# A change to a kernel

A Trainium2 kernel in Tile. Each change is traced through the code before it is run; then its result is given, and at the end why.

## The inputs

From the reference program:

~~~python
D_MODEL = 1024
BATCH = 1
SEQ = 1024
DEPTH = 1
DEC_BATCH = 8
DEC_SEQ = 1
PAST_LEN = 1024
PAGE_SIZE = 128
N_MEM = 256
NSA_HEADS = 8
NSA_KV_HEADS = 2
NSA_GROUP = NSA_HEADS // NSA_KV_HEADS
HEAD_DIM = 64
CMP_BLOCK = 32
CMP_STRIDE = 16
SEL_BLOCK = 64
SEL_TOP = 16
WINDOW = 512
Q_BLOCK = 128
N_KV_SLOTS = 4
FORCE_BONUS = 1e4
GLA_HEADS = 4
GLA_DK = 64
GLA_DV = 128
GLA_GATE_RANK = 16
GLA_GATE_TAU = 16.0
GLA_CHUNK = 64
X_HEADS = 4
X_HEAD_DIM = 128
N_BUCKETS = 32
MAX_DISTANCE = 128
D_FF = 2816
CONV_W = 3
N_BRANCH = 3
EPS = 1e-6
NEG_INF = -1e30
TINY = 1e-30
NSA_QW = NSA_HEADS * HEAD_DIM
NSA_KVW = 6 * NSA_KV_HEADS * HEAD_DIM
NSA_GW = 3 * NSA_HEADS
GLA_KW = GLA_HEADS * GLA_DK
GLA_VW = GLA_HEADS * GLA_DV
X_W = X_HEADS * X_HEAD_DIM
IN_SIZES = (NSA_QW, NSA_KVW, NSA_GW, GLA_KW, GLA_KW, GLA_VW, GLA_GATE_RANK, GLA_VW, X_W, N_BRANCH * D_MODEL)
D_IN = sum(IN_SIZES)
kernel_name = 'nsa_gla_memory_hybrid_step'
~~~

## The kernel

This version passes the check below. Parts that the changes do not touch are left out, as marked.

~~~python
from contextlib import ExitStack
import numpy as np
import concourse.bass as bass
import concourse.tile as tile
from concourse import mybir
FT = mybir.dt.float32
FR = mybir.dt.float32r
I32 = mybir.dt.int32
AF = mybir.ActivationFunctionType
OP = mybir.AluOpType
AX = mybir.AxisListType
PSUM = bass.MemoryType.PSUM
DRAM = bass.MemoryType.DRAM
P = 128
D = 1024
S = 1024
NB = 8
NT = S + NB
CHS = ((0, 384), (384, 768), (768, NT))
# ... lines 20 to 27 left out
NEG = -1e30
# ... lines 29 to 46 left out
def _const_tables():
# ... lines 48 to 51 left out
    f["edge"] = np.where(p[None, :] > p[:, None], 0.0, NEG)
# ... lines 53 to 76 left out
    big = np.concatenate([np.asarray(a, np.float32) for a in f.values()], 1)
# ... lines 78 to 93 left out
    oh = np.concatenate([dec, cx, near, far], 1)
    return big, off, oh
_BIG, _OFF, _OH = _const_tables()
O_CX, O_NEAR, O_FAR = SW, SW + 2032, SW + 2032 + 383
N_OH = _OH.shape[1]
def body(ctx, tc, A):
    nc = tc.nc
    V, SC, G, PE, SY = nc.vector, nc.scalar, nc.gpsimd, nc.tensor, nc.sync
    def pool(name, side=None):
        return tc.tile_pool(name=name, bufs=1, side=side, reuse_waits="tile")
    cp = ctx.enter_context(pool("cp"))
    wp = ctx.enter_context(pool("wp"))
    dp = ctx.enter_context(tc.tile_pool(name="dp", bufs=1, space=DRAM))
    pd = ctx.enter_context(tc.tile_pool(name="pd", bufs=2, space=PSUM))
    pt = ctx.enter_context(tc.tile_pool(name="pt", bufs=2, space=PSUM))
    ps = ctx.enter_context(tc.tile_pool(name="ps", bufs=3, space=PSUM))
    po = ctx.enter_context(tc.tile_pool(name="po", bufs=1, space=PSUM))
    def bank_d():
        return pd.tile([P, 512], FT, name="bd")
    def bank_t():
        return pt.tile([P, 512], FT, name="bt")
    def bank_s():
        return ps.tile([P, 512], FT, name="bs")
# ... lines 117 to 123 stand in the diff
    ident = C("id")
    def tr(out, in_):
        k, m = in_.shape
        if m > 64:
            PE.transpose(out, in_, ident[:k, :k])
        else:
            PE.matmul(out, in_, ident[:k, :k], start=True, stop=True)
    def skew(n, *stages):
        for i in range(n + max(lag for lag, _ in stages)):
            for lag, f in stages:
                if 0 <= i - lag < n:
                    f(i - lag)
    flip = [0]
    def copy(out, in_):
        flip[0] ^= 1
        if flip[0]:
            SC.activation(out, in_, AF.Copy)
        else:
            V.tensor_copy(out, in_)
    def pcopy(out, in_):
        G.tensor_scalar(out, in_, 1.0, 0.0, op0=OP.mult, op1=OP.add)
    def rstd_of(pl, ss, n, dim):
        v = pl.tile([P, n], FT, name=f"rv{n}", bufs=3)
        r = pl.tile([P, n], FT, name=f"rr{n}", bufs=3)
        k = ss.shape[0]
        V.tensor_scalar(v[:k], ss, 1.0 / dim, EPS, op0=OP.mult, op1=OP.add)
        G.tensor_tensor(r[:k], v[:k], C("mhalf")[:k, :n], op=OP.pow)
        return r
    def split(hi, lo, src):
        SC.activation(hi, src, AF.Copy)
        V.tensor_tensor(lo, src, hi.bitcast(FT), op=OP.subtract)
    def weights(kt, fill):
        raw = wp.tile([P, 1024], FT, name="wraw", bufs=3)
        hi = wp.tile([P, 1024], FR, name="whi", bufs=2)
        lo = wp.tile([P, 1024], FR, name="wlo", bufs=2)
        fill(raw.rearrange("p (k m) -> p k m", m=P)[:, :kt])
        n = kt * P
        split(hi[:, :n], lo[:, :n], raw[:, :n])
        return hi.rearrange("p (k m) -> p k m", m=P), lo.rearrange("p (k m) -> p k m", m=P)
    def mm3(out, w, ah, al, kt):
        n, last = 0, 3 * kt - 1
        for k in range(kt):
            for a, b in ((w[0], ah), (w[0], al), (w[1], ah)):
                PE.matmul(out, a[:, k], b(k), start=n == 0, stop=n == last)
                n += 1
    def dense(kt, fill, ah, al, evac, chunks=(0, 1, 2), bank=None):
        w = weights(kt, fill)
        for c in chunks:
            c0, c1 = CHS[c]
            b = (bank or bank_d)()
            cs = slice(c0, c1)
            mm3(b[:, :c1 - c0], w, lambda k: ah(k)[:, cs], lambda k: al(k)[:, cs], kt)
            evac(c, cs, b[:, :c1 - c0])
    def dense_cm(jobs, ah, al):
        ws = [weights(8, fill) for fill, _ in jobs]
        for c, (c0, c1) in enumerate(CHS):
            for w, (_, evac) in zip(ws, jobs):
                b = bank_d()[:, :c1 - c0]
                mm3(b, w, lambda k: ah(k)[:, c0:c1], lambda k: al(k)[:, c0:c1], 8)
                evac(c, slice(c0, c1), b)
    def colfill(wap, c0):
        v = wap.rearrange("(k p) m -> p k m", p=P)
        return lambda raw: SY.dma_start(raw, v[:, :, c0:c0 + P])
    def bcast(pl, name, ap, n):
# ... lines 188 to 206 stand in the diff
        ss = pl.tile([P, n], FT, name=f"ss{tag}", bufs=2)
        V.tensor_reduce(ss[:k], sq[:k].rearrange("p (a d) -> p a d", d=d), axis=AX.X, op=OP.add)
        return rstd_of(pl, ss[:k], n, d)
    gates = cp.tile([P, 9, 24], FT, name="gates")
    odec = cp.tile([P, 3, 4, NB], FT, name="odec")
    bfar = cp.tile([P, 8], FT, name="bfar")
    gqb = cp.tile([P, 64], FT, name="gqb")
    gkb = cp.tile([P, 3, 64], FT, name="gkb")
    pec = cp.tile([64, 2], FT, name="pec")
    gsm = cp.tile([P, 6, NB], FT, name="gsm")
    d_dbias = dp.tile([8, SW], FT, name="d_dbias")
    d_cx = dp.tile([8, 8, 2032], FT, name="d_cx")
    d_near = dp.tile([8, P, 383], FT, name="d_near")
    d_win = dp.tile([S, 256], FT, name="d_win")
    d_q = dp.tile([S, 512], FT, name="d_q")
    d_dec = dp.tile([NB, 1280], FT, name="d_dec")
    d_lr = dp.tile([16, NT], FT, name="d_lr")
    d_z = dp.tile([16 * P, NT], FT, name="d_z")
    d_g = dp.tile([24 * P, NT], FT, name="d_g")
    d_o = [dp.tile([512, S], FT, name=f"d_o{i}") for i in range(3)]
    d_v = dp.tile([NB, 512], FT, name="d_v")
    d_x1 = dp.tile([NT, D], FT, name="d_x1")
    xsrc = A["x_prompt"].rearrange("b (i p) d -> (b i) p d", p=P)
    xdec = A["x_sample"].rearrange("b t d -> (b t) d")
# ... lines 231 to 238 left out
    h_hi = hp.tile([P, 8, NT], FR, name="h_hi")
    h_lo = hp.tile([P, 8, NT], FR, name="h_lo")
    w1 = hp.tile([P, 2, 8, 2, 64], FT, name="w1")
    w2 = hp.tile([64, 2, 64], FT, name="w2")
    hh = lambda k: h_hi[:, k]
    hl = lambda k: h_lo[:, k]
    def fill_steps():
        def raw_copy(scale=1.0):
            return lambda o, b: SC.activation(o, b, AF.Copy, scale=scale)
        def silu2(o, b):
            SC.activation(o, b, AF.Tanh, scale=0.5)
            V.scalar_tensor_tensor(o, o, 1.0, b, op0=OP.add, op1=OP.mult)
        jobs = []
        row = 0
        for c0, n, fn in ((C_XQ, 4, raw_copy()), (C_GQ, 2, raw_copy(0.125)), (C_GK, 2, raw_copy()),
                          (C_GV, 4, raw_copy()), (C_R, 4, silu2)):
            for i in range(n):
                jobs.append((c0 + i * P, d_z, row, fn))
                row += 1
        for i in [br * 8 + m for br in (2, 1, 0) for m in range(8)]:
            jobs.append((C_M + i * P, d_g, i, lambda o, x: SC.activation(o, x, AF.Tanh, scale=0.5)))
        ws = weights(8, colfill(A["w_in"], jobs[0][0]))
        for n, (c0, dst, row, fn) in enumerate(jobs):
            w = ws
            for c, (t0, t1) in enumerate(CHS):
                b = bank_d()[:, :t1 - t0]
                for k in range(8):
                    for x, (wi, act) in enumerate(((0, h_hi), (0, h_lo), (1, h_hi))):
                        PE.matmul(b, w[wi][:, k], act[:, k, t0:t1], start=k == 0 and x == 0, stop=k == 7 and x == 2)
                    if k in (2, 5):
                        yield
                if c == 0 and n + 1 < len(jobs):
                    ws = weights(8, colfill(A["w_in"], jobs[n + 1][0]))
                st = hp.tile([P, CW], FT, name="st", bufs=4)[:, :t1 - t0]
                fn(st, b)
                SY.dma_start(dst[row * P:(row + 1) * P, t0:t1], st)
                yield
    fg = fill_steps()
    def tick(n=1):
        for _ in range(n):
            next(fg, None)
# ... lines 280 to 310 stand in the diff
    def cmp_weights(pl):
        pn = pl.tile([32, P], FT, name="pen")
        for s, nm in enumerate("kv"):
            src = A[f"cmp_{nm}_w1"]
            for r in range(2):
                SY.dma_start(w1[:, s, :, r], bass.AP(tensor=src.tensor, offset=r * 65536,
                                                     ap=[[64, P], [8192, 8], [1, 64]]))
            SY.dma_start(w2[:, s], A[f"cmp_{nm}_w2"])
            SY.dma_start(pn[16 * s:16 * s + 16],
                         A[f"cmp_{nm}_pe"].rearrange("(a j) d -> a (j d)", j=2))
        V.tensor_scalar(w2, w2, 0.5, None, op0=OP.mult)
        b = bank_t()
        tr(b[:, :32], pn)
        pe = pl.tile([P, 32], FT, name="pe")
        V.tensor_copy(pe, b[:, :32])
        b = bank_s()
        for s in range(2):
            for r in range(2):
                for jp in range(8):
                    PE.matmul(b[:1, s * 64:(s + 1) * 64], pe[:, s * 16 + r * 8 + jp:s * 16 + r * 8 + jp + 1], w1[:, s, jp, r],
                              start=r == 0 and jp == 0, stop=r == 1 and jp == 7)
        pr = pl.tile([1, P], FT, name="per")
        V.tensor_copy(pr, b[:1, :P])
        b = bank_t()
        for s in range(2):
            tr(b[:64, s:s + 1], pr[:, s * 64:(s + 1) * 64])
        V.tensor_copy(pec, b[:64, :2])
    def mem_kv():
        with pool("xa") as xa:
            gxk = bcast(xa, "gxk", A["g_x_k"], P)
            gmem = bcast(xa, "gmem", A["g_mem"], D)
            mt_hi = xa.tile([P, 8, 256], FR, name="mt_hi")
            mt_lo = xa.tile([P, 8, 256], FR, name="mt_lo")
            mkv = xa.tile([P, 2, D], FT, name="mkv")
            for i in range(2):
                xt = mkv[:, i]
                SY.dma_start(xt, A["mem_prompt"].rearrange("b (i p) d -> (b i) p d", p=P)[i])
                norm_block(xa, xt, P, gmem, mt_hi, mt_lo, i * P)
            wv = A["w_mem_kv"].rearrange("(k p) m -> p k m", p=P)
            for half in range(2):
                mb = [bank_s(), bank_s()]
                for kk in range(4):
                    raw = wp.tile([P, 1024], FT, name="wraw", bufs=3)
                    hi = wp.tile([P, 1024], FR, name="whi", bufs=2)
                    lo = wp.tile([P, 1024], FR, name="wlo", bufs=2)
                    SY.dma_start(raw.rearrange("p (k m) -> p k m", k=2),
                                 wv[:, 2 * kk:2 * kk + 2, half * 512:(half + 1) * 512])
                    split(hi, lo, raw)
                    for i in range(2):
                        for k2 in range(2):
                            k = 2 * kk + k2
                            for x, (aa, ww) in enumerate(((mt_hi, hi), (mt_lo, hi), (mt_hi, lo))):
                                PE.matmul(mb[i], aa[:, k, i * P:(i + 1) * P], ww[:, k2 * 512:(k2 + 1) * 512],
                                          start=k == 0 and x == 0, stop=k == 7 and x == 2)
                for i in range(2):
                    if half == 1:
                        SC.activation(mkv[:, i, 512:], mb[i], AF.Copy)
# ... lines 368 to 374 left out
    def kvjob(i):
        return colfill(A["w_in"], C_KV + i * P), lambda c, cs, b: SC.activation(kvT[i][:, cs], b, AF.Copy)
    dense_cm([kvjob(0), kvjob(1)], hh, hl)
    for i in range(2, 6):
        fill, evac = kvjob(i)
        dense(8, fill, hh, hl, evac)
    mem_kv()
    qT = [ap_.tile([P, NT], FT, name=f"qT{i}") for i in range(4)]
    for g in range(4):
        def qfill(raw, g=g):
            for kv in range(2):
                h = kv * 4 + g
                SY.dma_start(raw[:, :, kv * 64:kv * 64 + 64], w_in[:, :, h * 64:h * 64 + 64])
        dense(8, qfill, hh, hl, lambda c, cs, b, g=g: SC.activation(qT[g][:, cs], b, AF.Copy))
    smT = ap_.tile([P, NT], FT, name="smT")
    def small(raw):
        V.memset(raw, 0.0)
        SY.dma_start(raw[:, :, 0:24], w_in[:, :, C_G:C_G + 24])
        SY.dma_start(raw[:, :, 32:48], w_in[:, :, C_LR:C_LR + 16])
    dense(8, small, hh, hl, lambda c, cs, b: SC.activation(smT[:, cs], b, AF.Copy))
# ... lines 395 to 398 left out
    def nat_turn(i):
        k = P if i < 8 else NB
        ts = slice(i * P, i * P + k)
        b1, b2, bq = bank_t(), bank_t(), bank_s()
        row = atx.tile([P, 768], FT, name="krow", bufs=4)
        qn = atx.tile([P, 512], FT, name="qn", bufs=4)
        for s in range(4):
            tr(b1[:k, s * P:(s + 1) * P], kvT[s][:, ts])
        SC.activation(row[:k, :512], b1[:k], AF.Copy)
        tick()
        for g in range(4):
            tr(bq[:k, g * P:(g + 1) * P], qT[g][:, ts])
        SC.activation(qn[:k], bq[:k], AF.Copy)
        tick()
        for s in range(2):
            tr(b2[:k, s * P:(s + 1) * P], kvT[4 + s][:, ts])
        SC.activation(row[:k, 512:], b2[:k, :256], AF.Copy)
        bg = bank_s()
        PE.matmul(bg[:k, :24], smT[:24, ts], ident[:24, :24], start=True, stop=True)
# ... lines 418 to 428 left out
        V.tensor_reduce(ss[:k], sq[:k].rearrange("p (a d) -> p a d", d=64), axis=AX.X, op=OP.add)
        nat[i] = row, qn, rstd_of(atx, ss[:k], 12, 64), vs
        for v, g in zip(vs, (gqb[:k, None].to_broadcast([k, 8, 64]), gkb[:k, 1:2].to_broadcast([k, 2, 64]),
                             gkb[:k, 2:3].to_broadcast([k, 2, 64]))):
            V.tensor_tensor(v, v, g, op=OP.mult)
    def nat_norm(i):
        k = P if i < 8 else NB
        ts = slice(i * P, i * P + k)
        row, qn, r, vs = nat.pop(i)
        V.tensor_scalar(gates[:k, i], gates[:k, i], 1.0, 0.5, op0=OP.add, op1=OP.mult)
# ... lines 439 to 453 left out
    def compress(pl, X, k):
        hb = bank_s()
        hv = hb[:, :4 * k].rearrange("p (a c) -> p a c", c=k)
        xT = {}
        def turn(n):
            s, kv, jh = n // 4, n // 2 % 2, n % 2
            Xs = X(s, kv, jh)
            b = bank_t()
            bvw = b[:, :4 * k].rearrange("p (a c) -> p a c", c=k)
            for a in range(4):
                tr(bvw[:, a], Xs[:k, a * P:(a + 1) * P])
            t = xT[n] = pl.tile([P, 4, P], FT, name="xT", bufs=4)
            copy(t[:, :, :k], bvw)
            tick()
        def mult(n):
            s, kv, jh = n // 4, n // 2 % 2, n % 2
            for j in range(4):
                PE.matmul(hv[:, 2 * s + kv], w1[:, s, 4 * jh + j].rearrange("p r e -> p (r e)"), xT[n][:, j, :k],
                          start=jh == 0 and j == 0, stop=jh == 1 and j == 3)
        skew(8, (0, turn), (1, mult))
        up = pl.tile([64, 4, P], FT, name="cup", bufs=1)
        hid = pl.tile([64, 4, P], FT, name="chid", bufs=1)
        SC.activation(up[:, :, :k], hv[64:128], AF.Copy)
        V.memset(hid[:, :, k - 1:k], 0.0)
        V.tensor_tensor(hid[:, :, :k - 1], hv[0:64, :, :k - 1], up[:, :, 1:k], op=OP.add)
        for s in range(2):
            V.tensor_scalar(hid[:, 2 * s:2 * s + 2, :k], hid[:, 2 * s:2 * s + 2, :k], pec[:, s:s + 1], None, op0=OP.add)
        hx, ux = hid[:, :, :k], up[:, :, :k]
        SC.activation(ux, hx, AF.Square)
        V.tensor_scalar(ux, ux, 0.044715, 1.0, op0=OP.mult, op1=OP.add)
        V.tensor_tensor(ux, ux, hx, op=OP.mult)
        SC.activation(ux, ux, AF.Tanh, scale=0.7978845608028654)
        V.scalar_tensor_tensor(hx, ux, 1.0, hx, op0=OP.add, op1=OP.mult)
        tick(2)
        ob = bank_s()
        for s in range(2):
            for kv in range(2):
                o = (2 * s + kv) * 64
                PE.matmul(ob[:k, o:o + 64], hid[:, 2 * s + kv, :k], w2[:, s], start=True, stop=True)
        r = rstd_heads(pl, "c", ob[:k, :128], k, 2, 64)
        kc = pl.tile([P, 128], FT, name="kc", bufs=1)
        for kv in range(2):
            V.scalar_tensor_tensor(kc[:k, kv * 64:kv * 64 + 64], ob[:k, kv * 64:kv * 64 + 64], r[:k, kv:kv + 1],
                                   gkb[:k, 0], op0=OP.mult, op1=OP.mult)
        return kc, ob[:k, 128:256]
    def branch_in(m0, br, ot):
        for h in range(4):
            of = m0.tile([P, NT], FT, name="of", bufs=2)
            SY.dma_start(of[:, :S], d_o[br][h * P:(h + 1) * P])
            V.tensor_copy(of[:, S:], odec[:, br, h])
            split(ot[:, h], ot[:, 4 + h], of)
    def nsa():
# ... lines 506 to 552 left out
        groups = [(qb, gp) for qb in range(8) for gp in range(2)]
# ... lines 554 to 584 left out
    def nsa_q(npl, qb, gp, bufs=2):
# ... lines 586 to 595 left out
    def nsa_scores(st, npl, ring, kT, kcT, vS, vc2, nb_, cbi, ebi):
# ... lines 597 to 612 left out
        def segment(i, kaps, ops, cnt):
            bank = (bank_s, bank_d)[flip[0]]()
# ... lines 615 to 636 left out
        T = nk * P
        cut = [0, T] if T <= 512 else [0, min(512, T - 256), T]
        u0 = (7 - qb) * 8
        for i in range(4):
# ... lines 641 to 645 left out
            def sel(c0, c1, i=i, kv=kv, cnt=cnt, far=far, nbh=nbh):
                if c0 == 0:
                    st["S"][i] = ring.tile([P, T], FT, name="s_s")
# ... lines 649 to 740 left out
    def nsa_decode(dn):
# ... lines 742 to 753 left out
        R = 32
        bias = dn.tile([R, SW], FT, name="dbias")
        SY.dma_start(bias, bass.AP(tensor=d_dbias.tensor, offset=d_dbias.offset, ap=[[0, 4], [SW, 8], [1, SW]]))
        b = bank_t()
        bv = b[:, :32].rearrange("p (g b) -> p g b", b=NB)
        for g in range(4):
            tr(bv[:, g], qd[:, g * P:(g + 1) * P])
        qz = dn.tile([P, 4, 2, R], FT, name="dqz")
# ... lines 762 to 918 left out
    def xatt():
        with pool("xk", side="right") as xk:
# ... lines 921 to 939 left out
            with pool("xb", side="right") as xa:
# ... lines 941 to 972 left out
                def score(n):
                    i, hf = divmod(n, 2)
                    b = bank_s()
                    for x in range(2):
                        h = 2 * hf + x
                        o = b[:, x * 256:(x + 1) * 256]
                        for n_, (q_, k_) in enumerate(((xq_hi, mk_hi), (xq_hi, mk_lo), (xq_lo, mk_hi))):
                            PE.matmul(o, q_[:, h, i * P:(i + 1) * P], k_[:, h], start=n_ == 0, stop=n_ == 2)
# ... lines 981 to 983 left out
                    V.tensor_tensor(nm, mx, xr[:, 0:32].rearrange("p (h i) -> p i h", h=4)[:, i, 2 * hf:2 * hf + 2],
# ... lines 985 to 987 left out
                    for x in range(2):
                        h = 2 * hf + x
# ... lines 990 to 995 left out
                def turn(n):
                    tb = bank_t()
                    for x in range(2):
                        for m in range(2):
                            tr(tb[:, (2 * x + m) * P:(2 * x + m + 1) * P], prs[n][:, x, m * P:(m + 1) * P])
                    pT = pts[n] = xa.tile([P, 2, 2, P], FT, name="xpT", bufs=3)
                    copy(pT.rearrange("p x m t -> p (x m t)"), tb)
                def mult(n):
                    i, hf = divmod(n, 2)
                    if hf == 0:
                        obs[i] = bank_o()
                    for x in range(2):
                        h = 2 * hf + x
                        for m in range(2):
                            PE.matmul(obs[i][:, h * P:(h + 1) * P], mkv[:, m, 512 + h * P:512 + (h + 1) * P],
                                      pts[n][:, x, m], start=m == 0, stop=m == 1)
                    if hf:
                        ot = xa.tile([P, 512], FT, name="xot", bufs=2)
                        copy(ot, obs[i])
# ... lines 1015 to 1017 left out
            with pool("xd", side="right") as xd:
                xm = C("xd").rearrange("p (b c) -> p b c", c=32)[:, None].to_broadcast([P, 4, NB, 32])
                qz = xd.tile([P, 4, NB, 32], FT, name="xqz")
                V.tensor_tensor(qz, xm, xqd[:, :, :, None].to_broadcast([P, 4, NB, 32]), op=OP.mult)
# ... lines 1022 to 1025 left out
                def turn(b):
# ... lines 1027 to 1030 left out
                    for m in range(2):
                        tb = bank_t()
                        for h in range(4):
                            tr(tb[:, h * P:(h + 1) * P], kk[:, m, h * P:(h + 1) * P])
                        copy(kTt[:, :, m], tb.rearrange("p (h t) -> p h t", t=P))
                        tick(T_XD)
                def mult(b):
                    for h in range(4):
                        PE.matmul(sb[32 * h:32 * h + 32, :256], qz[:, h, b], kTs[b][:, h].rearrange("p m t -> p (m t)"),
# ... lines 1040 to 1051 left out
                for m in range(2):
                    tb = bank_t()
                    tr(tb[:, :P], pr[:, m * P:(m + 1) * P])
# ... lines 1055 to 1058 left out
                for b in range(NB):
                    for m in range(2):
                        for h in range(4):
                            PE.matmul(ob[32 * h:32 * h + 32, :P], pz[:, m, h, b], vv[:, b, m, h * P:(h + 1) * P],
                                      start=b == 0 and m == 0, stop=b == NB - 1 and m == 1)
                on = xd.tile([P, P], FT, name="dxo")
                copy(on, ob[:, :P])
                tick()
                tb = bank_t()
                tr(tb[:, :P], on)
                V.tensor_copy(odec[:, 2], tb[:, :P].rearrange("p (h c) -> p h c", c=32)[:, :, :NB])
    def gla():
        with pool("gp", side="right") as gpl:
# ... lines 1072 to 1078 left out
            rT = gpl.tile([P, 4, NT], FT, name="rT")
            la = gpl.tile([P, 2, NT], FT, name="la")
            qg = gpl.tile([P, 2, NT], FT, name="qg")
            kg = gpl.tile([P, 2, NT], FT, name="kg")
# ... lines 1083 to 1085 left out
            for a in range(2):
                for c0, c1 in CHS:
                    b = bank_s()
                    PE.matmul(b[:, :c1 - c0], wg[:, a * P:(a + 1) * P], lrT[:, c0:c1], start=True, stop=True)
                    SC.activation(zb[:, a, c0:c1], b[:, :c1 - c0], AF.Identity, bias=bg[:, a:a + 1])
# ... lines 1091 to 1101 left out
            for i in range(4):
                SY.dma_start(rT[:, i], d_z[(12 + i) * P:(13 + i) * P])
                for t in range(2):
# ... lines 1105 to 1108 left out
                    b = bank_t()
                    for j in range(4):
                        tr(b[:, j * P:(j + 1) * P], vT[:, j * P:(j + 1) * P])
                    copy(vn[:, 4 * t:4 * t + 4, i * P:(i + 1) * P], b.rearrange("p (j e) -> p j e", e=P))
                b = bank_t()
                tr(b[:NB, :P], vT[:, 512:520])
                copy(vdec[:NB, i * P:(i + 1) * P], b[:NB, :P])
            SY.dma_start(d_v, vdec[:NB])
            V.tensor_copy(gsm[:, 0:2], la[:, :, S:])
            V.tensor_copy(gsm[:, 2:4], qg[:, :, S:])
            V.tensor_copy(gsm[:, 4:6], kg[:, :, S:])
# ... lines 1120 to 1123 left out
            for a in range(2):
                for c in range(8):
                    V.tensor_tensor_scan(la[:, a, c * P:(c + 1) * P], ones, la[:, a, c * P:(c + 1) * P], 0.0,
                                         op0=OP.mult, op1=OP.add)
                SC.activation(elast[:, a], la[:, a, :S].rearrange("p (c t) -> p c t", t=P)[:, :, P - 1], AF.Exp)
            qz_ = []
            for i in range(4):
                t = gpl.tile([P, 2, 320], FT, name=f"qz{i}_")
                V.memset(t, 0.0)
                qz_.append(t)
            pre, mid = {}, {}
            def prep(c):
                ws = pre[c] = []
                for a in range(2):
# ... lines 1138 to 1154 left out
                    ws.append(w)
                    G.tensor_tensor(w[:, :P], kk, e1[:, 1], op=OP.mult)
                    G.tensor_tensor(w[:, P:2 * P], kk, e1[:, 3], op=OP.mult)
                    qz = qz_[2 * (c % 2) + a]
                    for h2 in range(2):
                        hs = slice(h2 * 64, h2 * 64 + 64)
                        V.tensor_tensor(qz[hs, h2, 0:128], qq[hs], e1[hs, 0], op=OP.mult)
                        G.tensor_tensor(qz[hs, h2, 128:256], qq[hs], e1[hs, 2], op=OP.mult)
                        V.tensor_tensor(qz[hs, h2, 256:320], qq[hs, 64:], e1[hs, 4, 64:], op=OP.mult)
                    V.tensor_tensor(w[:, 256:], kk[:, :64], e1[:, 4, :64], op=OP.mult)
            def pair(c):
                ab = bank_s()
                kt_ = gpl.tile([P, 2, P], FT, name="kt_", bufs=2)
                tb = bank_t()
                for a in range(2):
                    tr(tb[:, a * P:(a + 1) * P], pre[c][a][:, P:256])
# ... lines 1171 to 1181 stand in the diff
                tick(T_GLA)
                ub = bank_o()
                for a in range(2):
                    for h2 in range(2):
                        PE.matmul(ub[h2 * 64:h2 * 64 + 64, a * P:(a + 1) * P], kt_[:, a, h2 * 64:h2 * 64 + 64],
                                  vn[:, c, (2 * a + h2) * P:(2 * a + h2 + 1) * P], start=True, stop=True)
                ob = bank_s()
                for h in range(4):
                    a, h2 = divmod(h, 2)
                    PE.matmul(ob[:, h * P:(h + 1) * P], att[:, h], vn[:, c, h * P:(h + 1) * P], start=True, stop=c == 0)
                    if c:
                        PE.matmul(ob[:, h * P:(h + 1) * P], qz_[2 * (c % 2) + a][:, h2, 128:256], Sst[:, a],
                                  start=False, stop=True)
                for a in range(2):
                    if c == 0:
                        V.tensor_copy(Sst[:, a], ub[:, a * P:(a + 1) * P])
                    else:
                        V.scalar_tensor_tensor(Sst[:, a], Sst[:, a], elast[:, a, c:c + 1], ub[:, a * P:(a + 1) * P],
                                               op0=OP.mult, op1=OP.add)
# ... lines 1201 to 1205 left out
            def turn(c):
                on = mid[c]
                tb = bank_t()
                for h in range(4):
                    tr(tb[:, h * P:(h + 1) * P], on[:, h * P:(h + 1) * P])
# ... lines 1211 to 1217 left out
        with pool("gdl", side="right") as gdl:
# ... lines 1219 to 1222 left out
            SY.dma_start(rd, d_z[12 * P:16 * P].rearrange("(h p) t -> p h t", p=P)[:, :, S:])
# ... lines 1224 to 1228 left out
            qz = gdl.tile([P, 2, NB, 32], FT, name="gqz")
            V.memset(qz, 0.0)
            for b in range(NB):
                for a in range(2):
                    for h2 in range(2):
                        hs = slice(h2 * 64, h2 * 64 + 64)
                        col = (b // 4) * 4 + 2 * a + h2
                        V.tensor_copy(qz[hs, a, b, col:col + 1], gsm[hs, 2 + a, b:b + 1])
            ob = bank_o()
            for b in range(NB):
                vb = gdl.tile([P, 2, P], FT, name="vb", bufs=2)
                for h2 in range(2):
                    SY.dma_start(vb[h2 * 64:h2 * 64 + 64],
                                 bass.AP(tensor=d_v.tensor, offset=d_v.offset + b * 512 + h2 * P,
                                         ap=[[0, 64], [256, 2], [1, P]]))
                for a in range(2):
                    V.tensor_scalar(sd[:, b, a], sd[:, b, a], ed[:, a, b:b + 1], None, op0=OP.mult)
                    V.scalar_tensor_tensor(sd[:, b, a], vb[:, a], gsm[:, 4 + a, b:b + 1], sd[:, b, a],
                                           op0=OP.mult, op1=OP.add)
# ... lines 1248 to 1250 left out
                    PE.matmul(ob[r0:r0 + 32, :P], qz[:, a, b], sd[:, b, a], start=b < 4 and a == 0,
# ... lines 1252 to 1258 left out
            tb = bank_t()
            tr(tb[:, :P], on)
# ... lines 1261 to 1264 left out
    with pool("dn", side="right") as dn:
# ... lines 1266 to 1269 left out
    fq = ctx.enter_context(pool("fq", side="right"))
    with pool("mo") as mo:
        acc = mo.tile([P, 8, NT], FT, name="acc")
        for n, (br, wname) in enumerate(((2, "w_x_out"), (1, "w_gla_out"), (0, "w_nsa_out"))):
            if n == 1:
                ot = fq.tile([P, 8, NT], FR, name="m_lo")
            elif n == 2:
                ot = m0.tile([P, 8, NT], FR, name="oo")
                m_hi = fq.tile([P, 8, NT], FR, name="m_hi")
                m_lo = fq.tile([P, 8, NT], FR, name="m_lo")
            if n:
                branch_in(m0, br, ot)
            for m in range(8):
                tg = mo.tile([P, NT], FT, name="tg", bufs=2)
                SY.dma_start(tg, d_g[(br * 8 + m) * P:(br * 8 + m + 1) * P])
                def wfill(raw, m=m, br=br, wname=wname):
                    if br:
                        SY.dma_start(raw, A[wname].rearrange("(k p) m -> p k m", p=P)[:, :, m * P:(m + 1) * P])
                    else:
                        v = A[wname].rearrange("(k g d) m -> k d g m", k=2, d=64)
                        for kv in range(2):
                            SY.dma_start(raw[kv * 64:kv * 64 + 64], v[kv, :, :, m * P:(m + 1) * P])
                def mevac(c, cs, b, m=m, n=n, tg=tg):
                    if n == 0:
                        V.scalar_tensor_tensor(acc[:, m, cs], tg[:, cs], 1.0, b, op0=OP.add, op1=OP.mult)
                        return
                    tmp = mo.tile([P, CW], FT, name="mtmp", bufs=2)[:, :b.shape[-1]]
                    V.scalar_tensor_tensor(tmp, tg[:, cs], 1.0, b, op0=OP.add, op1=OP.mult)
                    if n == 1:
                        G.tensor_tensor(acc[:, m, cs], acc[:, m, cs], tmp, op=OP.add)
                        return
                    V.tensor_tensor(tmp, acc[:, m, cs], tmp, op=OP.add)
                    SC.activation(m_hi[:, m, cs], tmp, AF.Copy, scale=0.5)
                    V.scalar_tensor_tensor(m_lo[:, m, cs], tmp, 0.5, m_hi[:, m, cs].bitcast(FT),
                                           op0=OP.mult, op1=OP.subtract)
                dense(4, wfill, lambda k: ot[:, k], lambda k: ot[:, 4 + k], mevac)
    mctx.close()
    f_hi, f_lo = m_hi, m_lo
    with pool("wo") as wo:
        w_o = A["w_o"].rearrange("(k p) m -> k p m", p=P)
        oh_, ol_ = [], []
        for k in range(8):
            raw = wp.tile([P, 1024], FT, name="wraw", bufs=3)
            SY.dma_start(raw, w_o[k])
            oh_.append(wo.tile([P, D], FR, name=f"oh{k}"))
# ... lines 1315 to 1320 stand in the diff
            xt = wo.tile([P, D], FT, name="x2", bufs=3)
            SY.dma_start(xt[:k], xsrc[i] if i < 8 else xdec)
            for hf in range(2):
                cs = slice(hf * 512, (hf + 1) * 512)
                b = bank_s()
                n = 0
                for j in range(8):
                    for a_, w_ in ((m_hi, oh_), (m_lo, oh_), (m_hi, ol_)):
# ... lines 1329 to 1336 stand in the diff
    fp = ctx.enter_context(pool("fp"))
    with pool("fs", side="right") as fs:
        cwn = fs.tile([4 * FT_N, P], FT, name="cwn")
        SY.dma_start(cwn[:3 * FT_N], A["conv_w"].rearrange("w (f p) -> (w f) p", p=P))
        SY.dma_start(cwn[3 * FT_N:], A["conv_b"].rearrange("(f p) -> f p", p=P))
        b = bank_t()
        tr(b[:, :4 * FT_N], cwn)
        V.tensor_copy(cwt.rearrange("p w f -> p (w f)"), b[:, :4 * FT_N])
        b = bank_t()
        for f0 in range(0, FT_N, 8):
            n = min(8, FT_N - f0)
            scn = fs.tile([16, 8 * P], FT, name="scn")
            SY.dma_start(scn[:, :n * P], A["state_conv"].rearrange("b t f -> (b t) f")[:, f0 * P:(f0 + n) * P])
            for f in range(n):
                tr(b[:, (f0 + f) * 16:(f0 + f + 1) * 16], scn[:, f * P:(f + 1) * P])
        V.tensor_copy(scT.rearrange("p f t -> p (f t)"), b[:, :FT_N * 16])
    SY.dma_start(A["conv_s"][:, 0], A["state_conv"][:, 1])
    sizes = (3, 3, 3, 3, 3, 3, 2, 2)
    groups = [list(range(sum(sizes[:g]), sum(sizes[:g + 1]))) for g in range(len(sizes))]
    assert groups[-1][-1] == FT_N - 1
    yacc = fp.tile([P, 8, NT], FT, name="yacc")
# ... lines 1358 to 1365 stand in the diff
            dv = gx_[:, 2 + S:].rearrange("p (b x) -> p b x", x=3)
            V.tensor_copy(dv[:, :, 0:2], scT[:, f].rearrange("p (b t) -> p b t", t=2))
            def gevac(c, cs, b, gx_=gx_, dv=dv):
                n = b.shape[-1] - (NB if c == 2 else 0)
                SC.activation(gx_[:, 2 + cs.start:2 + cs.start + n], b[:, :n], AF.Copy)
                if c == 2:
                    V.tensor_copy(dv[:, :, 2], b[:, n:])
            dense(8, colfill(A["w_up"], FF + f * P), fh, fl, gevac)
            V.tensor_copy(gl[:, f, 0:2], gx_[:, S:S + 2])
            V.tensor_copy(gl[:, f, 2:10], dv[:, :, 2])
            cv = fp.tile([P, GW], FT, name="cv", bufs=2)
            n = GW - 2
            G.tensor_scalar(cv[:, :n], gx_[:, :n], cwt[:, 0, f:f + 1], cwt[:, 3, f:f + 1], op0=OP.mult, op1=OP.add)
            V.scalar_tensor_tensor(cv[:, :n], gx_[:, 1:n + 1], cwt[:, 1, f:f + 1], cv[:, :n], op0=OP.mult, op1=OP.add)
            V.scalar_tensor_tensor(cv[:, :n], gx_[:, 2:n + 2], cwt[:, 2, f:f + 1], cv[:, :n], op0=OP.mult, op1=OP.add)
            SC.activation(cv[:, :n], cv[:, :n], AF.Gelu_apprx_tanh)
            a_hi = fp.tile([P, NT], FR, name="a_hi", bufs=5)
            a_lo = fp.tile([P, NT], FR, name="a_lo", bufs=5)
            cvd = cv[:, 2 + S:2 + S + 24].rearrange("p (b x) -> p b x", x=3)[:, :, 0]
            def uevac(c, cs, b, cv=cv, cvd=cvd, a_hi=a_hi, a_lo=a_lo):
                w = b.shape[-1]
                n = w - (NB if c == 2 else 0)
                t = fp.tile([P, CW], FT, name="au", bufs=2)
                V.tensor_tensor(t[:, :n], cv[:, cs.start:cs.start + n], b[:, :n], op=OP.mult)
                if c == 2:
                    V.tensor_tensor(t[:, n:w], cvd, b[:, n:], op=OP.mult)
# ... lines 1392 to 1455 stand in the diff
        "g_x_k", "w_nsa_out", "w_gla_out", "w_x_out", "w_o", "g_ffn", "w_up", "conv_w", "conv_b", "w_down"]
_OUTS = [("y_p", (1, 1024, 1024)), ("y_s", (8, 1, 1024)), ("rows_p", (1, 1024, 4, 2, 64)),
         ("win_p", (1, 512, 2, 2, 64)), ("gla_p", (1, 4, 64, 128)), ("conv_p", (1, 2, 2816)),
         ("mem_kv_p", (1, 256, 2, 4, 128)), ("rows_s", (8, 1, 4, 2, 64)), ("win_s", (8, 512, 2, 2, 64)),
         ("gla_s", (8, 4, 64, 128)), ("conv_s", (8, 2, 2816))]
def build(inputs):
    import concourse.bacc as bacc
    nc = bacc.Bacc("TRN2", target_bir_lowering=False, num_devices=1)
    arrays = {n: np.ascontiguousarray(inputs[n]) for n in _INS}
    arrays["big"], arrays["oh"] = _BIG, _OH
    A = {}
    for n, a in arrays.items():
        A[n] = nc.dram_tensor(f"in_{n}", a.shape, mybir.dt.from_np(a.dtype), kind="ExternalInput").ap()
    for n, shape in _OUTS:
        A[n] = nc.dram_tensor(f"out_{n}", shape, FT, kind="ExternalOutput").ap()
# ... lines 1471 to 1479 left out
~~~

## The check

Each version is built for the chip and then run in the instruction-level simulator with its race detector on. The run must end, and the outputs must be finite and agree with the reference within bounds. A version can fail by a data race, a semaphore race, a deadlock, NaN or inf, wrong values, a read of memory that it has not written, or a refusal by the build. The simulator fills memory that was never written with NaN and refuses most reads of bytes that still belong to an earlier tile. Tile gives a tile its slot at its first write; tiles of one tag take their slots in the order in which the code first writes them, while other ready work may be reordered; a deadlock over slots is found when the kernel is built.

## Change 1, to the kernel above

~~~diff
--- before.py
+++ after.py
@@ -117,7 +117,6 @@
     def bank_o():
         return po.tile([P, 512], FT, name="bo")
     cb = cp.tile([P, _BIG.shape[1]], FT, name="cb")
-    SY.dma_start(cb[:, :192], A["big"][:, :192])
     def C(name, rows=P):
         o, w = _OFF[name]
         return cb[:rows, o:o + w]
@@ -188,19 +187,23 @@
         t = pl.tile([P, n], FT, name=name)
         SY.dma_start(t, bass.AP(tensor=ap.tensor, offset=ap.offset, ap=[[0, P], [1, n]]))
         return t
-    def norm_block(pl, xt, k, gb, hi, lo, t0):
+    def norm_rows(pl, xt, k, gb):
         sq = pl.tile([P, D], FT, name="nsq", bufs=1)
         ss = pl.tile([P, 1], FT, name="nss", bufs=2)
         SC.activation(sq[:k], xt[:k], AF.Square, accum_out=ss[:k])
         r = rstd_of(pl, ss[:k], 1, D)
         xn = pl.tile([P, D], FT, name="nxn", bufs=2)
         V.scalar_tensor_tensor(xn[:k], xt[:k], r[:k, 0:1], gb[:k], op0=OP.mult, op1=OP.mult)
+        return xn
+    def norm_turn(xn, k, hi, lo, t0):
         for h in range(2):
             b = bank_t()
             bv = b[:, :4 * k].rearrange("p (a t) -> p a t", t=k)
             for a in range(4):
                 tr(bv[:, a], xn[:k, (4 * h + a) * P:(4 * h + a + 1) * P])
             split(hi[:, 4 * h:4 * h + 4, t0:t0 + k], lo[:, 4 * h:4 * h + 4, t0:t0 + k], bv)
+    def norm_block(pl, xt, k, gb, hi, lo, t0):
+        norm_turn(norm_rows(pl, xt, k, gb), k, hi, lo, t0)
     def rstd_heads(pl, tag, src, k, n, d, bufs=2):
         sq = pl.tile([P, n * d], FT, name=f"sq{tag}", bufs=bufs)
         SC.activation(sq[:k], src, AF.Square)
@@ -280,31 +283,37 @@
     actx = ExitStack()
     ap_ = actx.enter_context(pool("ap"))
     kvT = [ap_.tile([P, NT], FT, name=f"kvT{i}") for i in range(6)]
-    with pool("xp") as xp:
+    with pool("xp") as xp, pool("bt", side="right") as bt_:
+        xts = []
+        def xload(i):
+            xts.append(xp.tile([P, D], FT, name="xt", bufs=3))
+            SY.dma_start(xts[i][:P if i < 8 else NB], xsrc[i] if i < 8 else xdec)
+        xload(0)
+        SY.dma_start(cb[:, :192], A["big"][:, :192])
         gmix = bcast(xp, "gmix", A["g_mix"], D)
+        xload(1)
         for i in range(9):
-            xt = xp.tile([P, D], FT, name="xt", bufs=3)
             k = P if i < 8 else NB
-            SY.dma_start(xt[:k], xsrc[i] if i < 8 else xdec)
-            norm_block(xp, xt, k, gmix, h_hi, h_lo, i * P)
-    SY.dma_start(cb[:, 192:], A["big"][:, 192:])
-    SY.dma_start(gqb, bass.AP(tensor=A["g_nsa_q"].tensor, offset=0, ap=[[0, P], [1, 64]]))
-    V.tensor_scalar(gqb, gqb, 0.125, None, op0=OP.mult)
-    SY.dma_start(gkb, bass.AP(tensor=A["g_nsa_k"].tensor, offset=0, ap=[[0, P], [64, 3], [1, 64]]))
-    SY.dma_start(bfar, bass.AP(tensor=A["rel_bias"].tensor, offset=31 * 8, ap=[[0, P], [1, 8]]))
-    with pool("bt") as bt_:
-        oh = bt_.tile([33, N_OH], FT, name="oh")
-        SY.dma_start(oh, A["oh"])
-        rb = bt_.tile([33, 8], FT, name="rb")
-        V.memset(rb, NEG)
-        SY.dma_start(rb[:32], A["rel_bias"])
-        bv = bt_.tile([8, N_OH], FT, name="bv")
-        n = N_OH
-        for c0 in range(0, n, 512):
-            w = min(512, n - c0)
-            b = bank_s()
-            PE.matmul(b[:8, :w], rb, oh[:, c0:c0 + w], start=True, stop=True)
-            copy(bv[:, c0:c0 + w], b[:8, :w])
+            if i > 1:
+                xload(i)
+            norm_block(xp, xts[i], k, gmix, h_hi, h_lo, i * P)
+            if i == 0:
+                rb = bt_.tile([33, 8], FT, name="rb")
+                V.memset(rb, NEG)
+                SY.dma_start(rb[:32], A["rel_bias"])
+                bv = bt_.tile([8, N_OH], FT, name="bv")
+                for c0 in range(0, N_OH, 512):
+                    w = min(512, N_OH - c0)
+                    oh = bt_.tile([33, 512], FT, name="oh", bufs=2)
+                    SY.dma_start(oh[:, :w], A["oh"][:, c0:c0 + w])
+                    b = bank_s()
+                    PE.matmul(b[:8, :w], rb, oh[:, :w], start=True, stop=True)
+                    copy(bv[:, c0:c0 + w], b[:8, :w])
+        SY.dma_start(cb[:, 192:], A["big"][:, 192:])
+        SY.dma_start(gqb, bass.AP(tensor=A["g_nsa_q"].tensor, offset=0, ap=[[0, P], [1, 64]]))
+        V.tensor_scalar(gqb, gqb, 0.125, None, op0=OP.mult)
+        SY.dma_start(gkb, bass.AP(tensor=A["g_nsa_k"].tensor, offset=0, ap=[[0, P], [64, 3], [1, 64]]))
+        SY.dma_start(bfar, bass.AP(tensor=A["rel_bias"].tensor, offset=31 * 8, ap=[[0, P], [1, 8]]))
         SY.dma_start(d_dbias, bv[:, :SW])
         SY.dma_start(d_cx, bv[:, None, O_CX:O_NEAR].to_broadcast([8, 8, 2032]))
         SY.dma_start(d_near, bv[:, None, O_NEAR:O_FAR].to_broadcast([8, P, 383]))
@@ -1171,11 +1180,10 @@
                 copy(kt_.rearrange("p a t -> p (a t)"), tb[:, :256])
                 for a in range(2):
                     w, qz = pre[c][a], qz_[2 * (c % 2) + a]
-                    for h2 in range(2):
-                        o = (2 * a + h2) * P
-                        PE.matmul(ab[:, o:o + 64], w[:, :P], qz[:, h2, :64], start=True, stop=True)
-                        PE.matmul(ab[0:64, o + 64:o + P], w[:, 256:], qz[:, h2, 256:320], start=True, stop=True)
-                        PE.matmul(ab[64:P, o + 64:o + P], w[:, 64:P], qz[:, h2, 64:128], start=True, stop=True)
+                    av = ab[:, 2 * a * P:2 * (a + 1) * P].rearrange("p (h t) -> p h t", t=P)
+                    PE.matmul(av[:, :, :64], w[:, :P], qz[:, :, :64], start=True, stop=True)
+                    PE.matmul(av[0:64, :, 64:], w[:, 256:], qz[:, :, 256:320], start=True, stop=True)
+                    PE.matmul(av[64:P, :, 64:], w[:, 64:P], qz[:, :, 64:128], start=True, stop=True)
                 att = gpl.tile([P, 4, P], FT, name="att", bufs=2)
                 V.tensor_tensor(att, ab.rearrange("p (h t) -> p h t", t=P),
                                 C("glam")[:, None, :].to_broadcast([P, 4, P]), op=OP.mult)
@@ -1315,6 +1323,7 @@
             ol_.append(wo.tile([P, D], FR, name=f"ol{k}"))
             split(oh_[k], ol_[k], raw)
         gffn = bcast(wo, "gffn", A["g_ffn"], D)
+        prev = None
         for i in (8, 0, 1, 2, 3, 4, 5, 6, 7):
             k = P if i < 8 else NB
             ts = slice(i * P, i * P + k)
@@ -1329,8 +1338,11 @@
                         PE.matmul(b[:k], a_[:, j, ts], w_[j][:, cs], start=n == 0, stop=n == 23)
                         n += 1
                 V.tensor_tensor(xt[:k, cs], xt[:k, cs], b[:k], op=OP.add)
+                if hf == 0 and prev:
+                    norm_turn(*prev)
             SY.dma_start(d_x1[ts], xt[:k])
-            norm_block(wo, xt, k, gffn, f_hi, f_lo, i * P)
+            prev = norm_rows(wo, xt, k, gffn), k, f_hi, f_lo, i * P
+        norm_turn(*prev)
     cwt = fq.tile([P, 4, FT_N], FT, name="cwt")
     gl = fq.tile([P, FT_N, 10], FT, name="gl")
     scT = fq.tile([P, FT_N, 16], FT, name="scT")
@@ -1358,8 +1370,22 @@
     GW = 2 + S + 24
     fh = lambda k: f_hi[:, k]
     fl = lambda k: f_lo[:, k]
+    ups = {}
+    def devac(gi, m, c, cs, b):
+        if gi == 0:
+            SC.activation(yacc[:, m, cs], b, AF.Copy)
+        else:
+            V.tensor_tensor(yacc[:, m, cs], yacc[:, m, cs], b, op=OP.add)
+    def w_dn(gi):
+        return A["w_down"].rearrange("(f p) m -> p f m", p=P)[:, groups[gi][0]:groups[gi][-1] + 1]
+    def down(gi):
+        ats = ups.pop(gi)
+        for m in range(8):
+            dense(len(ats), lambda raw: SY.dma_start(raw, w_dn(gi)[:, :, m * P:(m + 1) * P]),
+                  lambda k: ats[k][0], lambda k: ats[k][1],
+                  lambda c, cs, b: devac(gi, m, c, cs, b), bank=bank_s)
     for gi, grp in enumerate(groups):
-        ats = []
+        ats = ups[gi] = []
         for f in grp:
             gx_ = fp.tile([P, GW], FT, name="gx_", bufs=2)
             V.memset(gx_[:, 0:2], 0.0)
@@ -1392,64 +1418,54 @@
                 split(a_hi[:, cs], a_lo[:, cs], t[:, :w])
             dense(8, colfill(A["w_up"], f * P), fh, fl, uevac)
             ats.append((a_hi, a_lo))
-        last = gi == len(groups) - 1
-        def devac(m, c, cs, b, gi=gi):
-            if gi == 0:
-                SC.activation(yacc[:, m, cs], b, AF.Copy)
-            else:
-                V.tensor_tensor(yacc[:, m, cs], yacc[:, m, cs], b, op=OP.add)
-        wd = A["w_down"].rearrange("(f p) m -> p f m", p=P)[:, grp[0]:grp[0] + len(grp)]
-        if not last:
-            for m in range(8):
-                dense(len(grp), lambda raw: SY.dma_start(raw, wd[:, :, m * P:(m + 1) * P]),
-                      lambda k: ats[k][0], lambda k: ats[k][1],
-                      lambda c, cs, b: devac(m, c, cs, b), bank=bank_s)
-            continue
-        wl = []
-        for k in range(2):
-            raw = wp.tile([P, 1024], FT, name="wraw", bufs=3)
-            hi = wp.tile([P, 1024], FR, name="whi", bufs=2)
-            lo = wp.tile([P, 1024], FR, name="wlo", bufs=2)
-            SY.dma_start(raw, wd[:, k])
-            split(hi, lo, raw)
-            wl.append((hi, lo))
-        for f0, fn_ in ((0, 12), (12, 10)):
-            b = bank_t()
-            tr(b[:fn_ * 10, :P], gl[:, f0:f0 + fn_].rearrange("p f t -> p (f t)"))
-            go_ = fp.tile([P, P], FT, name="go_", bufs=2)
-            V.tensor_copy(go_[:fn_ * 10], b[:fn_ * 10, :P])
-            for f in range(fn_):
-                cs = slice((f0 + f) * P, (f0 + f + 1) * P)
-                SY.dma_start(A["conv_p"].rearrange("b t f -> (b t) f")[:, cs], go_[f * 10:f * 10 + 2])
-                SY.dma_start(A["conv_s"][:, 1, cs], go_[f * 10 + 2:f * 10 + 10])
-        xl = fq.tile([P, 8, NT], FR, name="m_hi").bitcast(FT)
-        xe = fq.tile([P, 8, NT], FR, name="m_lo").bitcast(FT)
-        for i in range(8):
-            SY.dma_start(xl[:, i, :D], d_x1[i * P:(i + 1) * P])
-        SY.dma_start(xe[:NB, 0, :D], d_x1[S:])
-        for c, (c0, c1) in enumerate(CHS):
-            cs = slice(c0, c1)
-            for m in range(8):
-                ms = slice(m * P, (m + 1) * P)
-                b = bank_s()[:, :c1 - c0]
-                n = 0
-                for k in range(2):
-                    for w_, a_ in ((0, 0), (0, 1), (1, 0)):
-                        PE.matmul(b, wl[k][w_][:, ms], ats[k][a_][:, cs], start=n == 0, stop=n == 5)
-                        n += 1
-                devac(m, c, cs, b)
-            for i in ((0, 1, 2), (3, 4, 5), (6, 7, 8))[c]:
-                k = P if i < 8 else NB
-                xt = xl[:, i, :D] if i < 8 else xe[:, 0, :D]
-                for hf in range(2):
-                    b = bank_t()
-                    for a in range(4):
-                        tr(b[:k, a * P:(a + 1) * P], yacc[:, 4 * hf + a, i * P:i * P + k])
-                    V.tensor_tensor(xt[:k, hf * 512:(hf + 1) * 512], xt[:k, hf * 512:(hf + 1) * 512], b[:k], op=OP.add)
-                if i < 8:
-                    SY.dma_start(A["y_p"].rearrange("b (i p) d -> (b i) p d", p=P)[i], xt)
-                else:
-                    SY.dma_start(A["y_s"].rearrange("b t d -> (b t) d"), xt[:k])
+            if gi and f == grp[0]:
+                down(gi - 1)
+    wl = []
+    for k in range(2):
+        raw = wp.tile([P, 1024], FT, name="wraw", bufs=3)
+        hi = wp.tile([P, 1024], FR, name="whi", bufs=2)
+        lo = wp.tile([P, 1024], FR, name="wlo", bufs=2)
+        SY.dma_start(raw, w_dn(gi)[:, k])
+        split(hi, lo, raw)
+        wl.append((hi, lo))
+    for f0, fn_ in ((0, 12), (12, 10)):
+        b = bank_t()
+        tr(b[:fn_ * 10, :P], gl[:, f0:f0 + fn_].rearrange("p f t -> p (f t)"))
+        go_ = fp.tile([P, P], FT, name="go_", bufs=2)
+        V.tensor_copy(go_[:fn_ * 10], b[:fn_ * 10, :P])
+        for f in range(fn_):
+            cs = slice((f0 + f) * P, (f0 + f + 1) * P)
+            SY.dma_start(A["conv_p"].rearrange("b t f -> (b t) f")[:, cs], go_[f * 10:f * 10 + 2])
+            SY.dma_start(A["conv_s"][:, 1, cs], go_[f * 10 + 2:f * 10 + 10])
+    xl = fq.tile([P, 8, NT], FR, name="m_hi").bitcast(FT)
+    xe = fq.tile([P, 8, NT], FR, name="m_lo").bitcast(FT)
+    for i in range(8):
+        SY.dma_start(xl[:, i, :D], d_x1[i * P:(i + 1) * P])
+    SY.dma_start(xe[:NB, 0, :D], d_x1[S:])
+    def y_half(i, hf):
+        k = P if i < 8 else NB
+        cs = slice(hf * 512, (hf + 1) * 512)
+        xt = xl[:, i, cs] if i < 8 else xe[:, 0, cs]
+        b = bank_t()
+        for a in range(4):
+            tr(b[:k, a * P:(a + 1) * P], yacc[:, 4 * hf + a, i * P:i * P + k])
+        V.tensor_tensor(xt[:k], xt[:k], b[:k], op=OP.add)
+        dst = A["y_p"].rearrange("b (i p) d -> (b i) p d", p=P)[i] if i < 8 else A["y_s"].rearrange("b t d -> (b t) d")
+        SY.dma_start(dst[:, cs], xt[:k])
+    for c, (c0, c1) in enumerate(CHS):
+        cs = slice(c0, c1)
+        for m in range(8):
+            ms = slice(m * P, (m + 1) * P)
+            b = bank_s()[:, :c1 - c0]
+            n = 0
+            for k in range(2):
+                for w_, a_ in ((0, 0), (0, 1), (1, 0)):
+                    PE.matmul(b, wl[k][w_][:, ms], ats[k][a_][:, cs], start=n == 0, stop=n == 5)
+                    n += 1
+            devac(gi, m, c, cs, b)
+            if m % 4 == 3:
+                for i in ((0, 1, 2), (3, 4, 5), (6, 7, 8))[c]:
+                    y_half(i, m // 4)
 _INS = ["x_prompt", "x_sample", "cache_kv", "cache_win", "state_gla", "state_conv", "cache_mem", "page_table",
         "mem_prompt", "g_mix", "w_in", "g_nsa_q", "g_nsa_k", "cmp_k_pe", "cmp_k_w1", "cmp_k_w2", "cmp_v_pe",
         "cmp_v_w1", "cmp_v_w2", "rel_bias", "w_gla_gate", "b_gla_gate", "g_gla_o", "g_mem", "w_mem_kv", "g_x_q",
~~~

### Trace

1. The hunks in order.
 - The early `SY.dma_start(cb[:, :192], ...)` is removed.
 - `norm_block` is split into `norm_rows` (tags `nsq`, `nss`, `nxn`) and `norm_turn` (`bt` PSUM banks, writes `hi`/`lo`).
 - The first stage opens `xp` and `bt` (right side) together. It prefetches `xt`, loads `cb[:, :192]` later, and builds `bv` from 512-wide `oh` tiles after block 0. The remaining small loads stay behind the loop.
 - In `pair`, the per-`h2` score matmuls become three 3-D ones per `a`.
 - In the `wo` stage, `norm_turn` of a block is deferred into the next block.
 - In the FFN, the down projection of group g moves behind the first `f` of group g+1. The tail is dedented, and `y_half` stores halves.

2. Constants first. Does anything read `cb` before the moved load? `ident` is only a view. The first printed readers are `C("mhalf")` in `rstd_of` and `ident` in `tr`, both reached through `norm_block(xp, xts[0], ...)`, after the new DMA in code order. The allocations of `gates` and the other `cp` tiles do not read `cb`. Lines 231 to 238 are left out, so they cannot be checked. The later `cb[:, 192:]` write covers disjoint columns, and its readers (`glam`, `xd`) come much later.

3. The `xt` rotation has `bufs=3`. `xload(0)` and `xload(1)` fill slots 0 and 1. i=0 and i=1 load nothing. i=2 takes slot 2, i=3 takes slot 0 (`xts[0]` was consumed at i=0), and i=8 takes slot 2 after `xts[5]`. The index is right, since one append happens per call in the order 0, 1, 2..8. `xload(8)` fills 8 rows from `xdec`, and the norm reads `xt[:8]`. No slot is asked for while its holder still has readers later in the code, so no cycle forms.

4. The bias tables. `rb` is [33, 8]: memset, then rows 0 to 31 by DMA, and row 32 stays NEG. Each `oh` tile gets `[:, :w]` from `A["oh"][:, c0:c0+w]`, and the matmul reads just `[:, :w]`, so the short last chunk leaves no unwritten read. `bv[:, c0:c0+w]` is filled chunk by chunk to `N_OH`, and only then do `d_dbias`, `d_cx` and `d_near` read it, still inside the `with`. `oh` with `bufs=2` frees a slot at each matmul. The number of `copy` calls is unchanged, so the parity of `flip[0]`, which `segment` uses for its bank choice, is what it was. The dropped `n = N_OH` has no printed reader.

5. Is there room with both pools open? `xp` holds `gmix` 4 KiB, `xt` 12, `nsq` 4, `nxn` 8, about 28 KiB. `bt` holds `bv` at 4·N_OH bytes plus `oh` 4 KiB. `SW` and the far width are not printed, so no total can be formed. The old stage held a full `oh` and a full `bv`, 8·N_OH bytes, on the same base. The later `mem_kv` pool needs at least `gmem` 4, `mt_hi`/`mt_lo` 16, `mkv` 8, `nsq` 4 and `nxn` 8, 40 KiB, over the same live `hp` and `ap` pools. The new stage is of similar size. A residual risk remains, with nothing printed showing an overflow.

6. The right-side pool closes before any other printed right-side pool (`xk`, `xb`, `xd`, `gp`, `gdl`, `dn`, `fq`, `fs`) opens, so stack order holds. Tile makes the reuse of its bytes wait for the `bv` DMAs.

7. GLA scores. `av` for a=0 is `ab[:, 0:256]` seen as [128, 2, 128], and for a=1 columns 256 to 511. `av[:, :, :64]` is [128, 2, 64] and the moving operand `qz[:, :, :64]` is [128, 2, 64] with step 320: 128 output columns inside one 2 KiB bank. Old targets for h2=1 were `o = (2a+1)*128`, columns `o:o+64`, the same as `av[:, 1, :64]`. The `[0:64]` and `[64:P]` outputs match likewise, with M=64 from `w[:, 256:]` and `w[:, 64:P]` and output starts on partitions 0 and 64.

8. Does `start=True` three times per `a` in one bank damage anything? The Trainium skill's PSUM page says `first_mm` clears bits, not data, over the bank and written quadrants. Every product here is one matmul with no later accumulation, so no partial sum is lost. `att` reads all of `ab`: columns 0 to 63 of each head over 128 rows, and 64 to 127 by two halves of rows. Nothing is left unwritten. The multi-dimensional free pattern keeps the partition in dim 0.

9. The `wo` stage normalises in place, because `f_hi, f_lo = m_hi, m_lo`. Could a deferred write destroy a column still to be read? Block 8 runs first. During block 0, after its hf=0 matmuls, `norm_turn(*prev)` writes columns 1024 to 1031, and both halves of block 8 have read those. During block 4 it writes 384 to 511, while block 4's hf=1 reads 512 to 639: disjoint. Block 7's turn comes after the loop, inside `with pool("wo")`. The tuple `(xn, k, f_hi, f_lo, i*P)` fits `norm_turn(xn, k, hi, lo, t0)`. `nxn` has two slots and one pending tile; the turn of i-1 precedes `norm_rows` of i. `d_x1[ts]` still stores `xt`, which `norm_rows` does not change.

10. FFN slots: `a_hi`/`a_lo` have `bufs=5`. Group 0 leaves 3 live; f=3 makes 4, then `down(0)` uses up three; f=4 and f=5 give 3 live. A middle trip, group 4 at f=12, again has 4. Group 7 at f=20 has 2+1, then `down(6)`, then f=21. The maximum is 4, so the slot question closes.

11. Late binding in `down`: `ats`, `gi`, `m` are locals or parameters, and `dense` calls its lambdas at once. `down(0)` copies into `yacc`, and groups 1 to 6 add. `w_dn(6)` spans f 18 to 19, with kt=2. Group 7 is used in the tail with `gi == 7`, `ats == ups[7]`, and `w_dn(7)[:, k]` for k 0 and 1. No `weights` call follows `wl`, so no later tile asks for its two `whi`/`wlo` slots.

12. The tail reuses tags `m_hi`/`m_lo` for `xl`/`xe`. The last readers of `f_hi` are the up projections at f=21, earlier in code, so the slot can be released. At m=3, `yacc` rows 0 to 3 of chunk c are complete and `y_half(i, 0)` reads those alone; m=7 gives 4 to 7. Chunk 0 covers blocks 0 to 2, chunk 2 columns 768 to 1031 covers 6, 7, 8. `cs` inside `y_half` is local, leaving the loop's `cs` alone. `xt[:8]` matches the [8, 512] slice of `y_s`, and the two stores touch disjoint columns.

13. No fault follows from the printed lines. The riskiest access is the delayed in-place write of `f_hi`/`f_lo`, closed by its landing on the previous block's columns after `if hf == 0 and prev`. What remains is the unformed space total of `xp` plus `bt`. The forecast is that the version passes.

Verdict before the run: it passes the check (chance of passing: 89 in 100).

### Result

The version passed the check.

## Why change 1 passed

A near version was refused by the build:

~~~text
ValueError: I-134 (InstTensorScalarPtr): ins[0], tensor 'bs_132', is in PSUM, which the Pool engine (nc.gpsimd) cannot read or write, and the compiler refuses it. Issue this instruction on nc.vector or nc.scalar, or give it a tensor in SBUF
  line 1492, in kernel: nc, arrays = build(inputs)
  line 1488, in build: body(ctx, tc, A)
  line 305, in body: pcopy(bv[:, c0:c0 + w], b[:8, :w])
  line 144, in pcopy: G.tensor_scalar(out, in_, 1.0, 0.0, op0=OP.mult, op1=OP.add)
~~~

From that version to this one:

~~~diff
--- before.py
+++ after.py
@@ -118,5 +118,4 @@
         return po.tile([P, 512], FT, name="bo")
     cb = cp.tile([P, _BIG.shape[1]], FT, name="cb")
-    SY.dma_start(cb[:, :192], A["big"][:, :192])
     def C(name, rows=P):
         o, w = _OFF[name]
@@ -291,17 +290,7 @@
             SY.dma_start(xts[i][:P if i < 8 else NB], xsrc[i] if i < 8 else xdec)
         xload(0)
+        SY.dma_start(cb[:, :192], A["big"][:, :192])
         gmix = bcast(xp, "gmix", A["g_mix"], D)
         xload(1)
-        rb = bt_.tile([33, 8], FT, name="rb")
-        V.memset(rb, NEG)
-        SY.dma_start(rb[:32], A["rel_bias"])
-        bv = bt_.tile([8, N_OH], FT, name="bv")
-        for c0 in range(0, N_OH, 512):
-            w = min(512, N_OH - c0)
-            oh = bt_.tile([33, 512], FT, name="oh", bufs=2)
-            SY.dma_start(oh[:, :w], A["oh"][:, c0:c0 + w])
-            b = bank_s()
-            PE.matmul(b[:8, :w], rb, oh[:, :w], start=True, stop=True)
-            pcopy(bv[:, c0:c0 + w], b[:8, :w])
         for i in range(9):
             k = P if i < 8 else NB
@@ -309,4 +298,16 @@
                 xload(i)
             norm_block(xp, xts[i], k, gmix, h_hi, h_lo, i * P)
+            if i == 0:
+                rb = bt_.tile([33, 8], FT, name="rb")
+                V.memset(rb, NEG)
+                SY.dma_start(rb[:32], A["rel_bias"])
+                bv = bt_.tile([8, N_OH], FT, name="bv")
+                for c0 in range(0, N_OH, 512):
+                    w = min(512, N_OH - c0)
+                    oh = bt_.tile([33, 512], FT, name="oh", bufs=2)
+                    SY.dma_start(oh[:, :w], A["oh"][:, c0:c0 + w])
+                    b = bank_s()
+                    PE.matmul(b[:8, :w], rb, oh[:, :w], start=True, stop=True)
+                    copy(bv[:, c0:c0 + w], b[:8, :w])
         SY.dma_start(cb[:, 192:], A["big"][:, 192:])
         SY.dma_start(gqb, bass.AP(tensor=A["g_nsa_q"].tensor, offset=0, ap=[[0, P], [1, 64]]))
~~~

The change could most easily have broken in the bias-table loop, now placed beside the first normalisation. Each chunk is a matmul into a `bank_s()` tile, which is PSUM, and has to be moved to `bv` in SBUF. The line that keeps this right is `copy(bv[:, c0:c0 + w], b[:8, :w])`. `copy` alternates `SC.activation` and `V.tensor_copy`, and both engines may read PSUM.

The near version had `pcopy(bv[:, c0:c0 + w], b[:8, :w])`, which issues `G.tensor_scalar`. The build refused it at I-134, naming `ins[0]`, tensor `bs_132`, as in PSUM, which the Pool engine cannot read or write. The Trainium skill's PSUM page gives the same rule, so message and page agree. The near version also ran the loop before block 0 and loaded `cb[:, :192]` earlier; the message concerns neither placement.

The other risks close in the code:
- `norm_turn(*prev)` overwrites only the previous block's columns of `m_hi`/`m_lo`, which both of that block's halves have already read.
- At most four `a_hi`/`a_lo` pairs are live against `bufs=5`.
- The 3-D GLA outputs cover the same columns as the old ones, each by a single matmul, so clearing has-written bits loses no partial sum.

On a chip. No chip run of this version is shown, and a pass in the simulator leaves that open.

The trace in hindsight. The forecast was right. Steps 7 to 12 carried it: score columns, deferred in-place writes, four live pairs at most, and the tail's half rows. Step 4 followed the bias loop for writes, slots and the parity of `flip[0]`, but never asked whether the engine behind `copy` may read the PSUM bank. That is the place where the near version failed. Step 5 could form no total because `SW` is not printed, so it rested partly on likeness to `mem_kv`; the build accepted the kernel, which settles that space doubt. Step 2 left lines 231 to 238 open, and the layout behind `C("mhalf")` is not printed either; the clean run settles both for the simulator.

To carry over. When a PSUM evacuation is moved or its copy helper swapped, open the helper and check which engine it issues on: `pcopy` issues on GpSimd, which cannot read PSUM, while `copy` uses ScalarE and VectorE.
